# A change to a kernel

A Trainium2 kernel in Tile for eight cores. Each change is traced through the code before it is run; then its result is given, and at the end why.

## The reference

~~~python
import jax, jax.numpy as jnp
from jax import lax
import numpy as np
D_MODEL = 1024
BATCH = 1
SEQ = 1024
DEPTH = 1
MIX_WIDTH = D_MODEL
CONV_WIDTH = MIX_WIDTH // 2
CONV_GROUPS = 8
CONV_GROUP_DIM = CONV_WIDTH // CONV_GROUPS
CONV_K = 3
SB_WIDTH = MIX_WIDTH - CONV_WIDTH
SB_HEADS = 8
SB_HEAD_DIM = SB_WIDTH // SB_HEADS
Q_BLOCK = 128
PROJ_WIDTH = 3 * CONV_WIDTH + 3 * SB_WIDTH
N_GROUPS = 4
EXPERTS_PER_GROUP = 8
N_EXPERTS = N_GROUPS * EXPERTS_PER_GROUP
TOP_K = 2
D_EXPERT = D_MODEL // 2
DISPATCH_BLOCK = 256
EPS = 1e-6
kernel_name = "hymba_conv_stickbreak_hiermoe"
def rms_norm(x, g):
    xf = x.astype(jnp.float32)
    y = xf * lax.rsqrt(jnp.mean(xf * xf, axis=-1, keepdims=True) + EPS)
    return (y * g.astype(jnp.float32)).astype(x.dtype)
def short_conv_mixer(gate_b, gate_c, h, conv_w):
    u = gate_c * h
    T = u.shape[1]
    up = jnp.pad(u, ((0, 0), (CONV_K - 1, 0), (0, 0)))
    y = sum(conv_w[i] * up[:, i:i + T] for i in range(CONV_K))
    return gate_b * y
def stick_breaking_attention(q, k, v):
    S = q.shape[2]
    scale = 1.0 / float(np.sqrt(SB_HEAD_DIM))
    outs = []
    for blk in range(S // Q_BLOCK):
        t0 = blk * Q_BLOCK
        L = t0 + Q_BLOCK
        qb = q[:, :, t0:L].astype(jnp.float32)
        kb = k[:, :, :L].astype(jnp.float32)
        vb = v[:, :, :L].astype(jnp.float32)
        z = jnp.einsum('bhqd,bhkd->bhqk', qb, kb) * scale
        t_idx = t0 + jnp.arange(Q_BLOCK)[:, None]
        s_idx = jnp.arange(L)[None, :]
        mask = s_idx < t_idx
        log_keep = jnp.where(mask, jax.nn.log_sigmoid(-z), 0.0)
        shifted = jnp.concatenate([log_keep[..., 1:], jnp.zeros_like(log_keep[..., :1])], axis=-1)
        suffix = lax.cumsum(shifted, axis=3, reverse=True)
        A = jnp.where(mask, jnp.exp(jax.nn.log_sigmoid(z) + suffix), 0.0)
        outs.append(jnp.einsum('bhqk,bhkd->bhqd', A, vb).astype(v.dtype))
    return jnp.concatenate(outs, axis=2)
def hierarchical_moe(xn, w_group, b_group, w_expert, b_expert, w1, w3, w2):
    Bsz, T, D = xn.shape
    N = Bsz * T
    xf = xn.reshape(N, D)
    g_logits = (xf @ w_group).astype(jnp.float32) + b_group.astype(jnp.float32)
    g_prob = jax.nn.softmax(g_logits, axis=-1)
    g_idx = jnp.argmax(g_logits, axis=-1).astype(jnp.int32)
    p_g = jnp.take_along_axis(g_prob, g_idx[:, None], axis=-1)
    e_logits = ((xf @ w_expert).astype(jnp.float32) + b_expert.astype(jnp.float32)).reshape(N, N_GROUPS, EXPERTS_PER_GROUP)
    e_in_group = jnp.take_along_axis(e_logits, g_idx[:, None, None], axis=1)[:, 0]
    top_v, top_i = lax.top_k(e_in_group, TOP_K)
    gate = (p_g * jax.nn.softmax(top_v, axis=-1)).reshape(-1)
    eid = (g_idx[:, None] * EXPERTS_PER_GROUP + top_i).reshape(-1).astype(jnp.int32)
    tok = jnp.repeat(jnp.arange(N, dtype=jnp.int32), TOP_K)
    NK = N * TOP_K
    e_s, tok_s, gate_s = lax.sort((eid, tok, gate), num_keys=1)
    counts = jnp.bincount(eid, length=N_EXPERTS).astype(jnp.int32)
    start = jnp.cumsum(counts) - counts
    pcounts = (counts + DISPATCH_BLOCK - 1) // DISPATCH_BLOCK * DISPATCH_BLOCK
    pend = jnp.cumsum(pcounts)
    pstart = pend - pcounts
    dest = pstart[e_s] + jnp.arange(NK, dtype=jnp.int32) - start[e_s]
    n_blocks = -(-NK // DISPATCH_BLOCK) + N_EXPERTS
    P = n_blocks * DISPATCH_BLOCK
    buf_tok = jnp.full((P,), N, dtype=jnp.int32).at[dest].set(tok_s)
    buf_gate = jnp.zeros((P,), jnp.float32).at[dest].set(gate_s)
    blk_start = jnp.arange(n_blocks, dtype=jnp.int32) * DISPATCH_BLOCK
    blk_e = jnp.clip(jnp.searchsorted(pend, blk_start, side='right'), 0, N_EXPERTS - 1).astype(jnp.int32)
    x_pad = jnp.concatenate([xf, jnp.zeros((1, D), xf.dtype)], axis=0)
    xin = x_pad[buf_tok].reshape(n_blocks, DISPATCH_BLOCK, D)
    def expert_block(args):
        xb, e = args
        h = jax.nn.silu(xb @ w1[e]) * (xb @ w3[e])
        return h @ w2[e]
    y = lax.map(expert_block, (xin, blk_e)).reshape(P, D).astype(jnp.float32)
    out = jnp.zeros((N + 1, D), jnp.float32).at[buf_tok].add(y * buf_gate[:, None])[:N]
    return out.astype(xn.dtype).reshape(Bsz, T, D)
def setup_float32(seed: int = 0) -> dict:
    key = jax.random.key(0)
    ks = jax.random.split(key, 20)
    f32 = jnp.float32
    nrm = lambda k, shape, s: jax.random.normal(k, shape, f32) * s
    gain = lambda k, shape: 1.0 + 0.02 * jax.random.normal(k, shape, f32)
    return {
        "x": jax.random.normal(ks[0], (BATCH, SEQ, D_MODEL), f32),
        "norm_mix_w": gain(ks[1], (DEPTH, D_MODEL)),
        "w_in": nrm(ks[2], (DEPTH, D_MODEL, PROJ_WIDTH), D_MODEL ** -0.5),
        "conv_w": nrm(ks[3], (DEPTH, CONV_K, CONV_WIDTH), CONV_K ** -0.5),
        "q_norm_w": gain(ks[4], (DEPTH, SB_HEAD_DIM)),
        "k_norm_w": gain(ks[5], (DEPTH, SB_HEAD_DIM)),
        "group_norm_conv_w": gain(ks[6], (DEPTH, CONV_GROUPS, CONV_GROUP_DIM)),
        "group_norm_attn_w": gain(ks[7], (DEPTH, SB_HEADS, SB_HEAD_DIM)),
        "w_out": nrm(ks[8], (DEPTH, MIX_WIDTH, D_MODEL), MIX_WIDTH ** -0.5),
        "norm_ffn_w": gain(ks[9], (DEPTH, D_MODEL)),
        "w_group": nrm(ks[10], (DEPTH, D_MODEL, N_GROUPS), D_MODEL ** -0.5),
        "b_group": nrm(ks[11], (DEPTH, N_GROUPS), 0.01),
        "w_expert": nrm(ks[12], (DEPTH, D_MODEL, N_EXPERTS), D_MODEL ** -0.5),
        "b_expert": nrm(ks[13], (DEPTH, N_EXPERTS), 0.01),
        "w1": nrm(ks[14], (DEPTH, N_EXPERTS, D_MODEL, D_EXPERT), D_MODEL ** -0.5),
        "w3": nrm(ks[15], (DEPTH, N_EXPERTS, D_MODEL, D_EXPERT), D_MODEL ** -0.5),
        "w2": nrm(ks[16], (DEPTH, N_EXPERTS, D_EXPERT, D_MODEL), D_EXPERT ** -0.5),
    }
def reference_float32(x, norm_mix_w, w_in, conv_w, q_norm_w, k_norm_w, group_norm_conv_w, group_norm_attn_w, w_out, norm_ffn_w, w_group, b_group, w_expert, b_expert, w1, w3, w2):
    Bsz, S, _ = x.shape
    for l in range(DEPTH):
        xn = rms_norm(x, norm_mix_w[l])
        proj = xn @ w_in[l]
        c_b, c_c, c_h = jnp.split(proj[..., :3 * CONV_WIDTH], 3, axis=-1)
        q, k, v = jnp.split(proj[..., 3 * CONV_WIDTH:], 3, axis=-1)
        yc = short_conv_mixer(c_b, c_c, c_h, conv_w[l])
        yc = rms_norm(yc.reshape(Bsz, S, CONV_GROUPS, CONV_GROUP_DIM), group_norm_conv_w[l]).reshape(Bsz, S, CONV_WIDTH)
        to_heads = lambda t: t.reshape(Bsz, S, SB_HEADS, SB_HEAD_DIM)
        qh = rms_norm(to_heads(q), q_norm_w[l]).transpose(0, 2, 1, 3)
        kh = rms_norm(to_heads(k), k_norm_w[l]).transpose(0, 2, 1, 3)
        vh = to_heads(v).transpose(0, 2, 1, 3)
        ya = stick_breaking_attention(qh, kh, vh).transpose(0, 2, 1, 3)
        ya = rms_norm(ya, group_norm_attn_w[l]).reshape(Bsz, S, SB_WIDTH)
        x = x + jnp.concatenate([yc, ya], axis=-1) @ w_out[l]
        x = x + hierarchical_moe(rms_norm(x, norm_ffn_w[l]), w_group[l], b_group[l], w_expert[l], b_expert[l], w1[l], w3[l], w2[l])
    return x
_drawn_inputs = setup_float32
def setup_float32(seed=0):
    import zlib
    import numpy as np
    out = dict(_drawn_inputs(seed))
    spreads = {}
    factors = {'q_norm_w': 4.857,
     'k_norm_w': 4.541,
     'group_norm_conv_w': 3.256,
     'group_norm_attn_w': 3.355,
     'norm_ffn_w': 3.024,
     'b_group': 6.345,
     'b_expert': 5.432}
    for name, (base, spread) in spreads.items():
        noise = np.random.default_rng([zlib.crc32(name.encode()), seed]).standard_normal(out[name].shape)
        drawn = base * np.exp(spread * noise) if base else spread * noise
        out[name] = __import__('jax').numpy.asarray(drawn.astype(out[name].dtype))
    for name, factor in factors.items():
        out[name] = (out[name] * factor).astype(out[name].dtype)
    return out
def setup_inputs():
    return {k: jnp.asarray(v).astype(jnp.bfloat16) for k, v in setup_float32(0).items()}
def reference(**inputs):
    out = reference_float32(**{k: v.astype(jnp.float32) for k, v in inputs.items()})
    return jax.tree.map(lambda v: v.astype(jnp.bfloat16), out)
~~~

## The kernel

This version passes the check below. Parts that the changes do not touch are left out, as marked.

~~~python
import concourse.bass as bass
import concourse.tile as tile
from concourse import mybir
BF = mybir.dt.bfloat16
F32 = mybir.dt.float32
I32 = mybir.dt.int32
F16 = mybir.dt.float16
ALU = mybir.AluOpType
ACTF = mybir.ActivationFunctionType
AX = mybir.AxisListType
GROUPS = [list(range(8))]
EPS = 1e-6
C8 = ("core_a", "core_b", "hbm")
JT = 3
JC = JT * 128
def input_shard_spec():
    return {
        "conv_w": (None, None, C8),
        "group_norm_conv_w": (None, C8, None),
# ... lines 20 to 26 stand in the diff
    out = outs[0]
    x = ins["x"][0]
    w_in = ins["w_in"][0]
# ... lines 30 to 36 stand in the diff
    wp = wpool_cm.__enter__()
    front_cm = tc.sbuf_pool(name="front", bufs=1)
    fp = front_cm.__enter__()
    work_cm = tc.sbuf_pool(name="work", bufs=2)
    wk = work_cm.__enter__()
    win = fp.tile([128, 8, 384], BF, name="win")
    seg = [1536, 2048, 0, 512, 1024, 2560]
    xt = [fp.tile([128, 1024], BF, name="xt", bufs=4) for i in range(8)]
    rows = cp.tile([24, 128], BF, name="rows")
    brow = cp.tile([1, 512], BF, name="brow")
    nc.sync.dma_start(out=xt[0][:], in_=x[0:128, :])
    for s, b in enumerate(seg):
        nc.sync.dma_start(
            out=win[:, :, s * 64:(s + 1) * 64],
            in_=w_in[:, bass.ds(pid * 64 + b, 64)].rearrange("(k p) c -> p k c", p=128),
        )
    nc.scalar.dma_start(out=rows[0:8, :], in_=ins["norm_mix_w"][0].rearrange("(k p) -> k p", p=128))
    nc.scalar.dma_start(out=rows[8:16, :], in_=ins["norm_ffn_w"][0].rearrange("(k p) -> k p", p=128))
    nc.scalar.dma_start(out=rows[16:17, 0:64], in_=ins["group_norm_conv_w"][0])
    nc.scalar.dma_start(out=rows[16:17, 64:128], in_=ins["group_norm_attn_w"][0])
    nc.scalar.dma_start(out=brow[0:1, 0:64], in_=ins["conv_w"][0, 1:2, :])
    nc.scalar.dma_start(out=brow[0:1, 64:128], in_=ins["conv_w"][0, 0:1, :])
    nc.scalar.dma_start(out=brow[0:1, 128:192], in_=ins["conv_w"][0, 2:3, :])
    nc.scalar.dma_start(out=brow[0:1, 192:256], in_=ins["q_norm_w"][:, :])
    nc.scalar.dma_start(out=brow[0:1, 256:320], in_=ins["k_norm_w"][:, :])
    nc.scalar.dma_start(out=brow[0:1, 320:324], in_=ins["b_group"][:, :])
    nc.scalar.dma_start(out=brow[0:1, 324:356], in_=ins["b_expert"][:, :])
    for i in range(1, 8):
        nc.sync.dma_start(out=xt[i][:], in_=x[i * 128:(i + 1) * 128, :])
    wout = wp.tile([128, 8, 1024], BF, name="wout")
    nc.sync.dma_start(out=wout[0:64], in_=w_out[0:512, :].rearrange("(c p) d -> p c d", p=64))
    nc.sync.dma_start(out=wout[64:128], in_=w_out[512:1024, :].rearrange("(c p) d -> p c d", p=64))
    wr = cp.tile([128, 8, 36], BF, name="wr")
    nc.scalar.dma_start(out=wr[:, :, 0:4], in_=ins["w_group"][0].rearrange("(k p) c -> p k c", p=128))
    nc.scalar.dma_start(out=wr[:, :, 4:36], in_=ins["w_expert"][0].rearrange("(k p) c -> p k c", p=128))
    xown = cp.tile([128, 1024], BF, name="xown")
    nc.sync.dma_start(out=xown[:], in_=x[bass.ds(pid * 128, 128), :])
    w1s, w3s, w2s = [], [], []
    w13 = wp.tile([128, 8, 8, 512], BF, name="w13")
    for e in range(4):
        a = w13[:, 2 * e]
        b = w13[:, 2 * e + 1]
        w1s.append(a)
# ... lines 80 to 88 stand in the diff
    nc.gpsimd.memset(ob[:], 1.0)
    zf = cp.tile([128, 128], F32, name="zf")
    nc.gpsimd.memset(zf[:], 0.0)
    def diag(name, base, src, dt):
        t = cp.tile([128, 128], dt, name=name)
        nc.gpsimd.affine_select(out=t[:], in_=src[:], pattern=[[1, 128]], compare_op=ALU.not_equal,
                                fill=1.0, base=base, channel_multiplier=-1)
        return t
    identb = diag("identb", 0, zb, BF)
    identf = diag("identf", 0, zf, F32)
    S1 = diag("S1", -1, zb, BF)
    S2 = diag("S2", -2, zb, BF)
    E1 = diag("E1", 127, zb, BF)
    E2 = diag("E2", 126, zb, BF)
    maskb = cp.tile([128, 128], BF, name="maskb")
    nc.gpsimd.affine_select(out=maskb[:], in_=zb[:], pattern=[[-1, 128]], compare_op=ALU.is_gt,
                            fill=-30000.0, base=0, channel_multiplier=1)
    tri = cp.tile([128, 128], BF, name="tri")
    nc.gpsimd.affine_select(out=tri[:], in_=ob[:], pattern=[[1, 128]], compare_op=ALU.is_gt,
                            fill=0.0, base=0, channel_multiplier=-1)
    iota16 = cp.tile([128, JC], F16, name="iota16")
    nc.gpsimd.iota(iota16[:], pattern=[[1, JC]], base=0, channel_multiplier=0, allow_small_or_imprecise_dtypes=True)
    pidx = cp.tile([128, 1], F32, name="pidx")
    nc.gpsimd.iota(pidx[:], pattern=[[1, 1]], base=0, channel_multiplier=1, allow_small_or_imprecise_dtypes=True)
    tbase = cp.tile([128, 8], F32, name="tbase")
    nc.gpsimd.iota(tbase[:], pattern=[[128, 8]], base=0, channel_multiplier=0, allow_small_or_imprecise_dtypes=True)
    mhalf = cp.tile([128, 8], F32, name="mhalf")
    nc.gpsimd.memset(mhalf[:], -0.5)
    def rsq(dst, src):
        n = src.shape[-1]
        nc.gpsimd.tensor_tensor(out=dst, in0=src, in1=mhalf[:, 0:n], op=ALU.pow)
    ps_cm = tc.psum_pool(name="psA", bufs=1)
    pp = ps_cm.__enter__()
    vecs = cp.tile([128, 24], F32, name="vecs")
    pv = pp.tile([128, 512], F32, name="small")
    nc.tensor.matmul(pv[:, 0:17], rows[0:17, :], identb[0:17, 0:17], start=True, stop=True)
    nc.vector.tensor_copy(out=vecs[:, 0:17], in_=pv[:, 0:17])
    bc = cp.tile([128, 512], F32, name="bc")
    pb = pp.tile([128, 512], F32, name="small")
    nc.tensor.matmul(pb[:, 0:356], ob[0:1, :], brow[0:1, 0:356], start=True, stop=True)
    nc.vector.tensor_copy(out=bc[:, 0:356], in_=pb[:, 0:356])
    gqk = cp.tile([128, 64], F32, name="gqk")
    nc.vector.tensor_mul(out=gqk[:], in0=bc[:, 192:256], in1=bc[:, 256:320])
    w3c = bc[:, 0:192].rearrange("p (i c) -> p i c", i=3)
    gn = vecs[:, 16:17]
    Wh = fp.tile([128, 8, 384], BF, name="Wh")
    Wl = fp.tile([128, 8, 384], BF, name="Wl")
    for k in range(8):
        nc.scalar.activation(out=Wh[:, k], in_=win[:, k], func=ACTF.Copy, scale=vecs[:, k:k + 1])
        nc.vector.scalar_tensor_tensor(out=Wl[:, k], in0=win[:, k], scalar=vecs[:, k:k + 1], in1=Wh[:, k],
                                       op0=ALU.mult, op1=ALU.subtract)
    wrg = cp.tile([128, 8, 36], F32, name="wrg")
    for k in range(8):
        nc.gpsimd.tensor_scalar(out=wrg[:, k], in0=wr[:, k], scalar1=vecs[:, 8 + k:9 + k], scalar2=None, op0=ALU.mult)
    QKT = fp.tile([128, 3, 1024], BF, name="QKT")
    ytx = cp.tile([128, 8, 256], BF, name="ytx")
    yrx = cp.tile([128, 8, 256], BF, name="yrx")
    msx = fp.tile([128, 8], F32, name="msx")
    rstd = fp.tile([128, 8], F32, name="rstd")
    Ths, Tls, dvs = [], [], []
    for i in range(8):
        if i % 2 == 0:
            junk = wk.tile([128, 1024], BF, name="junk", bufs=1)
            nc.vector.tensor_tensor_reduce(out=junk[:], in0=xt[i][:], in1=xt[i][:], scale=1.0 / 1024, scalar=EPS,
                                           op0=ALU.mult, op1=ALU.add, accum_out=msx[:, i:i + 1])
        else:
            junk2 = wk.tile([128, 1024], BF, name="junk2", bufs=1)
            ms0 = wk.tile([128, 1], F32, name="ms0")
            nc.scalar.activation(out=junk2[:], in_=xt[i][:], func=ACTF.Square, scale=1.0 / 32, accum_out=ms0[:])
            nc.gpsimd.tensor_scalar(out=msx[:, i:i + 1], in0=ms0[:], scalar1=EPS, scalar2=None, op0=ALU.add)
        rsq(rstd[:, i:i + 1], msx[:, i:i + 1])
        pT = pp.tile([128, 8, 128], BF, name="pT")
        for k in range(8):
            nc.tensor.transpose(pT[:, k], xt[i][:, k * 128:(k + 1) * 128], identb[:])
        xT = wk.tile([128, 8, 128], BF, name="xT")
        nc.vector.tensor_copy(out=xT[:], in_=pT[:])
        pj = pp.tile([128, 384], F32, name="pj")
        for k in range(8):
            nc.tensor.matmul(pj[:], xT[:, k], Wh[:, k], start=(k == 0), stop=False)
            nc.tensor.matmul(pj[:], xT[:, k], Wl[:, k], start=False, stop=(k == 7))
        pr = wk.tile([128, 576], F32, name="pr")
        nc.scalar.activation(out=pr[:, 0:384], in_=pj[:], func=ACTF.Copy, scale=rstd[:, i:i + 1])
        st = wk.tile([128, 2], F32, name="st")
        sq = wk.tile([128, 64], F32, name="sq")
        nc.vector.tensor_tensor_reduce(out=sq[:], in0=pr[:, 0:64], in1=pr[:, 0:64], scale=1.0 / 64, scalar=EPS,
                                       op0=ALU.mult, op1=ALU.add, accum_out=st[:, 0:1])
        sq2 = wk.tile([128, 64], F32, name="sq2")
        nc.vector.tensor_tensor_reduce(out=sq2[:], in0=pr[:, 64:128], in1=pr[:, 64:128], scale=1.0 / 64, scalar=EPS,
                                       op0=ALU.mult, op1=ALU.add, accum_out=st[:, 1:2])
# ... lines 178 to 180 left out
        nc.gpsimd.tensor_scalar(out=qn[:], in0=pr[:, 0:64], scalar1=rqk[:, 0:1], scalar2=None, op0=ALU.mult)
        kn = wk.tile([128, 64], F32, name="kn")
        nc.vector.scalar_tensor_tensor(out=kn[:], in0=pr[:, 64:128], scalar=rqk[:, 1:2], in1=gqk[:],
                                       op0=ALU.mult, op1=ALU.mult)
# ... lines 185 to 192 left out
        for a in range(3):
            nc.tensor.transpose(pq[:, a], qk[:, a], identb[:])
        nc.scalar.copy(out=QKT[:, :, i * 128:(i + 1) * 128], in_=pq[:])
        u = wk.tile([128, 64], F32, name="u")
        nc.gpsimd.tensor_mul(out=u[:], in0=pr[:, 192:256], in1=pr[:, 256:320])
        nc.gpsimd.tensor_mul(out=pr[:, 384:576].rearrange("p (i c) -> p i c", i=3), in0=w3c,
                             in1=u[:].unsqueeze(1).broadcast_to([128, 3, 64]))
        Th = fp.tile([128, 192], BF, name=f"Th{i % 3}")
        Tl = fp.tile([128, 192], BF, name=f"Tl{i % 3}")
        nc.gpsimd.tensor_copy(out=Th[:], in_=pr[:, 320:512])
        nc.gpsimd.tensor_sub(out=Tl[:], in0=pr[:, 320:512], in1=Th[:])
        sh = pp.tile([128, 128], F32, name="small")
        nc.tensor.matmul(sh[:], S1[:], Th[:, 0:128], start=True, stop=False)
        if i > 0:
            nc.tensor.matmul(sh[:], E1[:], Ths[-1][:, 0:128], start=False, stop=False)
            nc.tensor.matmul(sh[:], E1[:], Tls[-1][:, 0:128], start=False, stop=False)
            nc.tensor.matmul(sh[:, 64:128], E2[:], Ths[-1][:, 128:192], start=False, stop=False, skip_group_check=True)
            nc.tensor.matmul(sh[:, 64:128], E2[:], Tls[-1][:, 128:192], start=False, stop=False, skip_group_check=True)
        nc.tensor.matmul(sh[:, 64:128], S2[:], Th[:, 128:192], start=False, stop=False, skip_group_check=True)
        nc.tensor.matmul(sh[:, 64:128], S2[:], Tl[:, 128:192], start=False, stop=False, skip_group_check=True)
        nc.tensor.matmul(sh[:], S1[:], Tl[:, 0:128], start=False, stop=True)
        Ths.append(Th)
        Tls.append(Tl)
        dvf = wk.tile([128, 64], F32, name="dvf")
        nc.vector.tensor_sub(out=dvf[:], in0=sh[:, 0:64], in1=pr[:, 320:384])
        dv = fp.tile([128, 2, 64], BF, name=f"dv{i}")
        nc.gpsimd.tensor_copy(out=dv[:, 0], in_=dvf[:])
        nc.gpsimd.tensor_sub(out=dv[:, 1], in0=dvf[:], in1=dv[:, 0])
        dvs.append(dv)
        yn = wk.tile([128, 128], F32, name="yn")
        yc = wk.tile([128, 64], F32, name="yc")
        nc.vector.tensor_add(out=yc[:], in0=sh[:, 64:128], in1=pr[:, 512:576])
        nc.gpsimd.tensor_mul(out=yc[:], in0=yc[:], in1=pr[:, 128:192])
        sc = wk.tile([128, 2], F32, name="sc")
        sq3 = wk.tile([128, 64], F32, name="sq3")
        nc.vector.tensor_tensor_reduce(out=sq3[:], in0=yc[:], in1=yc[:], scale=1.0 / 64, scalar=EPS,
                                       op0=ALU.mult, op1=ALU.add, accum_out=sc[:, 0:1])
        rc = wk.tile([128, 2], F32, name="rc")
        rsq(rc[:, 0:1], sc[:, 0:1])
        nc.gpsimd.tensor_scalar(out=yn[:, 0:64], in0=yc[:], scalar1=rc[:, 0:1], scalar2=None, op0=ALU.mult)
        n = (i + 1) * 128
        chunks = [(512, n), (0, 512)] if n > 512 else [(0, n)]
        Pt = wk.tile([128, 1024], F32, name="Pt")
        hi = wk.tile([128, 1024], BF, name="hi")
        lo = wk.tile([128, 1024], BF, name="lo")
        for ci, (lo_k, hi_k) in enumerate(chunks):
            m = hi_k - lo_k
            z = pp.tile([128, 512], F32, name="z")
            qs = QKT[:, 0, i * 128:(i + 1) * 128]
            dg = (hi_k == n)
            nc.tensor.matmul(z[:, 0:m], qs, QKT[:, 1, lo_k:hi_k], start=True, stop=False)
            if dg:
                nc.tensor.matmul(z[:, m - 128:m], identb[:], maskb[:], start=False, stop=False, skip_group_check=True)
            nc.tensor.matmul(z[:, 0:m], qs, QKT[:, 2, lo_k:hi_k], start=False, stop=True)
            kap = wk.tile([128, 512], F32, name="kap")
            nc.scalar.activation(out=kap[:, 0:m], in_=z[:, 0:m], func=ACTF.Sigmoid, scale=-0.125)
            init = 1.0 if ci == 0 else Pt[:, hi_k:hi_k + 1]
            nc.vector.tensor_tensor_scan(out=Pt[:, lo_k:hi_k][:, ::-1], data0=kap[:, 0:m][:, ::-1],
                                         data1=kap[:, 0:m][:, ::-1], initial=init, op0=ALU.mult, op1=ALU.bypass)
            pt = pp.tile([128, 512], F32, name="pt")
            for kb in range(m // 128):
                nc.tensor.transpose(pt[:, kb * 128:(kb + 1) * 128], Pt[:, lo_k + kb * 128:lo_k + (kb + 1) * 128], identf[:])
            nc.scalar.activation(out=hi[:, lo_k:hi_k], in_=pt[:, 0:m], func=ACTF.Copy, bias=-1.0)
            nc.vector.scalar_tensor_tensor(out=lo[:, lo_k:hi_k], in0=pt[:, 0:m], scalar=1.0, in1=hi[:, lo_k:hi_k],
                                           op0=ALU.subtract, op1=ALU.subtract)
        o = pp.tile([128, 64], F32, name="o")
        kbs = [kb for (a, b) in chunks for kb in range(a // 128, b // 128)]
        for t, kb in enumerate(kbs):
            hs = hi[:, kb * 128:(kb + 1) * 128]
            nc.tensor.matmul(o[:], hs, dvs[kb][:, 0], start=(t == 0), stop=False)
            nc.tensor.matmul(o[:], hs, dvs[kb][:, 1], start=False, stop=False)
            nc.tensor.matmul(o[:], lo[:, kb * 128:(kb + 1) * 128], dvs[kb][:, 0], start=False, stop=(t == len(kbs) - 1))
        jo = wk.tile([128, 64], F32, name="jo")
        nc.scalar.activation(out=jo[:], in_=o[:], func=ACTF.Square, scale=0.125, accum_out=sc[:, 1:2])
        nc.gpsimd.tensor_scalar(out=sc[:, 1:2], in0=sc[:, 1:2], scalar1=EPS, scalar2=None, op0=ALU.add)
        rsq(rc[:, 1:2], sc[:, 1:2])
        nc.vector.tensor_scalar(out=yn[:, 64:128], in0=o[:], scalar1=rc[:, 1:2], scalar2=None, op0=ALU.mult)
        py = pp.tile([128, 128], F32, name="small")
        nc.tensor.transpose(py[:], yn[:], identf[:])
        nc.scalar.activation(out=ytx[:, i, 0:128], in_=py[:], func=ACTF.Copy, scale=gn)
        nc.vector.scalar_tensor_tensor(out=ytx[:, i, 128:256], in0=py[:], scalar=gn, in1=ytx[:, i, 0:128],
                                       op0=ALU.mult, op1=ALU.subtract)
    ps_cm.__exit__(None, None, None)
# ... lines 276 to 283 stand in the diff
    mp = mid_cm.__enter__()
    psb_cm = tc.psum_pool(name="psB", bufs=1)
    pq = psb_cm.__enter__()
    xp = pq.tile([128, 1024], F32, name="xp")
    for h in range(2):
        for r in range(8):
# ... lines 290 to 299 stand in the diff
        nc.vector.tensor_add(out=x1[:, sl], in0=xp[:, sl], in1=xown[:, sl])
        nc.scalar.activation(out=jk[:, sl], in_=x1[:, sl], func=ACTF.Square, scale=1.0 / 32, accum_out=ss2[:, h:h + 1])
        pT2 = pq.tile([128, 4, 128], F32, name=f"pT2_{h}")
        for k in range(4):
            nc.tensor.transpose(pT2[:, k], x1[:, (4 * h + k) * 128:(4 * h + k + 1) * 128], identf[:])
        if h == 0:
            nc.vector.tensor_copy(out=x1T[:, 0:4], in_=pT2[:])
        else:
            nc.scalar.copy(out=x1T[:, 4:8], in_=pT2[:])
    for k in range(8):
        nc.tensor.matmul(pl[:], x1T[:, k], wrg[:, k], start=(k == 0), stop=(k == 7))
    ms2 = mp.tile([128, 1], F32, name="ms2")
    nc.vector.scalar_tensor_tensor(out=ms2[:], in0=ss2[:, 0:1], scalar=EPS, in1=ss2[:, 1:2], op0=ALU.add, op1=ALU.add)
    r2 = mp.tile([128, 1], F32, name="r2")
    rsq(r2[:], ms2[:])
# ... lines 315 to 321 stand in the diff
    lg = mp.tile([128, 36], F32, name="lg")
    nc.vector.scalar_tensor_tensor(out=lg[:], in0=pl[:], scalar=r2[:, 0:1], in1=bc[:, 320:356], op0=ALU.mult, op1=ALU.add)
    gmx = mp.tile([128, 1], F32, name="gmx")
    nc.vector.tensor_reduce(out=gmx[:], in_=lg[:, 0:4], axis=AX.X, op=ALU.max)
    gs = mp.tile([128, 4], F32, name="gs")
    nc.vector.tensor_scalar(out=gs[:], in0=lg[:, 0:4], scalar1=gmx[:, 0:1], scalar2=None, op0=ALU.subtract)
    gmask = mp.tile([128, 4], F32, name="gmask")
    nc.vector.tensor_scalar(out=gmask[:], in0=gs[:], scalar1=0.0, scalar2=None, op0=ALU.is_ge)
    sg1 = mp.tile([128, 4], F32, name="sg1")
    nc.scalar.activation(out=sg1[:], in_=gs[:], func=ACTF.Sigmoid)
    sg2 = mp.tile([128, 4], F32, name="sg2")
    nc.scalar.activation(out=sg2[:], in_=gs[:], func=ACTF.Sigmoid, scale=-1.0)
    nc.vector.reciprocal(out=sg2[:], in_=sg2[:])
    gx = mp.tile([128, 4], F32, name="gx")
    gsum = mp.tile([128, 1], F32, name="gsum")
    nc.vector.tensor_tensor_reduce(out=gx[:], in0=sg1[:], in1=sg2[:], scale=1.0, scalar=0.0, op0=ALU.mult, op1=ALU.add,
                                   accum_out=gsum[:])
    pg = mp.tile([128, 1], F32, name="pg")
    nc.vector.reciprocal(out=pg[:], in_=gsum[:])
    gneg = mp.tile([128, 4], F32, name="gneg")
    nc.vector.tensor_scalar(out=gneg[:], in0=gmask[:], scalar1=1.0, scalar2=1e30, op0=ALU.subtract, op1=ALU.mult)
    elm = mp.tile([128, 4, 8], F32, name="elm")
    nc.vector.tensor_tensor(out=elm[:], in0=lg[:, 4:36].rearrange("p (g e) -> p g e", g=4),
                            in1=gneg[:].unsqueeze(2).broadcast_to([128, 4, 8]), op=ALU.add)
    mx8 = mp.tile([128, 8], F32, name="mx8")
    nc.vector.max(out=mx8[:], in_=elm[:].rearrange("p g e -> p (g e)"))
    vs = mp.tile([128, 1], F32, name="vs")
    nc.vector.scalar_tensor_tensor(out=vs[:], in0=mx8[:, 0:1], scalar=-1.0, in1=mx8[:, 1:2], op0=ALU.mult, op1=ALU.subtract)
    sel = mp.tile([128, 32], F32, name="sel")
    elf = elm[:].rearrange("p g e -> p (g e)")
    nc.vector.tensor_scalar(out=sel[:], in0=elf, scalar1=mx8[:, 1:2], scalar2=pg[:, 0:1], op0=ALU.is_ge, op1=ALU.mult)
    elc = mp.tile([128, 32], F32, name="elc")
    nc.vector.tensor_scalar(out=elc[:], in0=elf, scalar1=-1e4, scalar2=None, op0=ALU.max)
    ge = mp.tile([128, 32], F32, name="ge")
    nc.scalar.activation(out=ge[:], in_=elc[:], func=ACTF.Sigmoid, scale=2.0, bias=vs[:, 0:1])
    itx = mp.tile([128, 8, 8], F32, name="itx")
    irx = mp.tile([128, 8, 8], F32, name="irx")
    nc.vector.memset(itx[:], 0.0)
    nc.vector.tensor_tensor(out=itx[:, :, 0:4], in0=ge[:].rearrange("p (s e) -> p s e", s=8),
                            in1=sel[:].rearrange("p (s e) -> p s e", s=8), op=ALU.mult)
# ... lines 362 to 369 stand in the diff
    info = mp.tile([128, 8, 8], F32, name="info")
    nc.vector.tensor_copy(out=info[:], in_=irx[:])
    mk = mp.tile([128, 8, 5], BF, name="mk")
    nc.vector.tensor_scalar(out=mk[:], in0=info[:, :, 0:5], scalar1=0.0, scalar2=None, op0=ALU.is_gt)
    ppos = pq.tile([128, 8, 5], F32, name="ppos")
    mkf = mk[:].rearrange("p t c -> p (t c)")
    nc.tensor.matmul(ppos[:].rearrange("p t c -> p (t c)"), zb[:], mkf, start=True, stop=False)
    for t in range(7):
        nc.tensor.matmul(ppos[:, t + 1:8, :], ob[:], mk[:, t:t + 1, :].broadcast_to([128, 7 - t, 5]),
                         start=False, stop=False, skip_group_check=True)
    nc.tensor.matmul(ppos[:].rearrange("p t c -> p (t c)"), tri[:], mkf, start=False, stop=True)
    pos = mp.tile([128, 8, 5], F32, name="pos")
    mneg = mp.tile([128, 8, 5], F32, name="mneg")
    nc.vector.tensor_scalar(out=mneg[:], in0=mk[:], scalar1=1.0, scalar2=-2000.0, op0=ALU.subtract, op1=ALU.mult)
    nc.vector.tensor_tensor(out=pos[:], in0=ppos[:], in1=mneg[:], op=ALU.add)
    tokc = mp.tile([128, 8, 2], BF, name="tokc")
    nc.gpsimd.tensor_copy(out=tokc[:, :, 0:1].rearrange("p t o -> p (t o)"), in_=tbase[:])
    nc.gpsimd.tensor_copy(out=tokc[:, :, 1:2].rearrange("p t o -> p (t o)"), in_=pidx[:, 0:1].broadcast_to([128, 8]))
    cols = mp.tile([128, 5, 8, 6], BF, name="cols")
    nc.gpsimd.tensor_copy(out=cols[:, :, :, 0:2], in_=tokc[:].unsqueeze(1).broadcast_to([128, 5, 8, 2]))
    for e in range(4):
        nc.vector.tensor_copy(out=cols[:, e, :, 2], in_=info[:, :, e])
        nc.vector.tensor_sub(out=cols[:, e, :, 3], in0=info[:, :, e], in1=cols[:, e, :, 2])
# ... lines 393 to 403 stand in the diff
    for t in range(8):
        nc.gpsimd.tensor_scalar(out=OHG[:, t], in0=iota16[:], scalar1=pos[:, t, 4:5], scalar2=None, op0=ALU.is_equal)
    meta = mp.tile([128, 4, 6], F32, name="meta")
# ... lines 407 to 413 stand in the diff
            nc.tensor.matmul(pm[:], OH[:, e, t], cols[:, e, t], start=(t == 0), stop=(t == 7))
        nc.vector.tensor_copy(out=meta[:, e], in_=pm[:])
        nc.vector.tensor_tensor(out=smeta[:, e], in0=meta[:, e, 0:6:2], in1=meta[:, e, 1:6:2], op=ALU.add)
        nc.vector.tensor_copy(out=mi[:, e:e + 1], in_=smeta[:, e, 0:1])
# ... lines 418 to 445 stand in the diff
    psb_cm.__exit__(None, None, None)
    ex_cm = tc.sbuf_pool(name="ex", bufs=2)
    ep = ex_cm.__enter__()
# ... lines 449 to 496 stand in the diff
~~~

## The check

Each version is built for the chip and then run in the instruction-level simulator with its race detector on. The run must end, and the outputs must be finite and agree with the reference within bounds. A version can fail by a data race, a semaphore race, a deadlock, NaN or inf, wrong values, a read of memory that it has not written, or a refusal by the build. The simulator fills memory that was never written with NaN and refuses most reads of bytes that still belong to an earlier tile. Tile gives a tile its slot at its first write; tiles of one tag take their slots in the order in which the code first writes them, while other ready work may be reordered; a deadlock over slots is found when the kernel is built. The race detector takes semaphore waits and drains, with what follows from them, as order. Queue order serves between TensorE's matmuls and transposes, except in the row-tile case below; on another engine it does not order a compute instruction's write after an earlier compute instruction's read, whatever the distance. It also counts as data races, when nothing orders them, two engines on one PSUM bank and 32-partition quadrant, reads included; two matmuls from different row tiles of one tiling mode into one bank and quadrant; and two Pool instructions in which different Q7 cores both read or both write the same 16 partitions, the cores being counted from each operand's start partition. A wait on an engine's compute instruction covers its earlier compute instructions. Most reads of SBUF or PSUM bytes last written under another tensor's name are refused, padding included.

## Change 1, to the kernel above

~~~diff
--- before.py
+++ after.py
@@ -20,7 +20,7 @@
         "group_norm_attn_w": (None, C8, None),
         "w1": (None, C8, None, None),
         "w3": (None, C8, None, None),
-        "w2": (None, C8, None, None),
+        "w2": (None, ("core_a", "core_b"), None, "hbm"),
     }
 def kernel(tc, ins, outs):
     nc = tc.nc
@@ -30,7 +30,6 @@
     w_out = ins["w_out"][0]
     pid = nc.sync.partition_id()
     xh_dram = nc.dram_tensor("xh_all", [1024, 1024], BF)
-    const = tc.alloc_pool if False else None
     cpool_cm = tc.sbuf_pool(name="const", bufs=1)
     cp = cpool_cm.__enter__()
     wpool_cm = tc.sbuf_pool(name="weights", bufs=1)
@@ -80,9 +79,8 @@
         w3s.append(b)
         nc.sync.dma_start(out=a, in_=ins["w1"][0, e].rearrange("(k p) h -> p k h", p=128))
         nc.sync.dma_start(out=b, in_=ins["w3"][0, e].rearrange("(k p) h -> p k h", p=128))
-    for e in range(4):
-        c = wp.tile([128, 4, 1024], BF, name=f"w2_{e}")
-        w2s.append(c)
+    w2t = wp.tile([128, 8, 4, 512], BF, name="w2t")
+    pidv = nc.vector.partition_id()
     zb = cp.tile([128, 128], BF, name="zb")
     nc.gpsimd.memset(zb[:], 0.0)
     ob = cp.tile([128, 128], BF, name="ob")
@@ -276,8 +274,8 @@
     with tc.collective(replica_groups=GROUPS, shared_outs=[yrx[:]], sems=1) as cc:
         inc = cc.remote_dma_broadcast_einops(yrx[:], ytx[:], remote_sem=cc.sems[0], rearrange="R p S f -> S p R f")
         cc.wait_inc(cc.sems[0], inc, acquire=[yrx[:]])
-    for e in range(4):
-        nc.sync.dma_start(out=w2s[e][:], in_=ins["w2"][0, e].rearrange("(k p) h -> p k h", p=128))
+    for e in range(8):
+        nc.sync.dma_start(out=w2t[:, e], in_=ins["w2"][0, e].rearrange("(k p) h -> p k h", p=128))
     work_cm.__exit__(None, None, None)
     front_cm.__exit__(None, None, None)
     mid_cm = tc.sbuf_pool(name="mid", bufs=1)
@@ -290,10 +288,11 @@
             for l in range(2):
                 nc.tensor.matmul(xp[:, h * 512:(h + 1) * 512], yrx[:, r, l * 128:(l + 1) * 128],
                                  wout[:, r, h * 512:(h + 1) * 512], start=(r == 0 and l == 0), stop=(r == 7 and l == 1))
-    x1 = mp.tile([128, 1024], F32, name="x1")
+    X1A = mp.tile([128, 2112], F32, name="X1A")
+    x1 = X1A[:, 0:1024]
+    x1T = X1A[:, 1024:2048].rearrange("p (k t) -> p k t", k=8)
     ss2 = mp.tile([128, 2], F32, name="ss2")
     jk = mp.tile([128, 1024], BF, name="jk")
-    x1T = mp.tile([128, 8, 128], F32, name="x1T")
     pl = pq.tile([128, 36], F32, name="pl")
     for h in range(2):
         sl = slice(h * 512, (h + 1) * 512)
@@ -315,7 +314,7 @@
     rms2 = mp.tile([128, 1], F32, name="rms2")
     nc.vector.reciprocal(out=rms2[:], in_=r2[:])
     xh = mp.tile([128, 1024], BF, name="xh")
-    nc.vector.tensor_scalar(out=xh[:], in0=x1[:], scalar1=r2[:, 0:1], scalar2=None, op0=ALU.mult)
+    nc.vector.tensor_scalar(out=xh[:], in0=x1, scalar1=r2[:, 0:1], scalar2=None, op0=ALU.mult)
     with tc.collective(replica_groups=GROUPS, shared_outs=[xh_dram[:]], sems=1) as cc:
         inc = cc.remote_dma_broadcast_einops(xh_dram[:], xh[:], remote_sem=cc.sems[0], repeat="R p f -> S (R p) f")
         cc.wait_inc(cc.sems[0], inc, acquire=[xh_dram[:]])
@@ -362,8 +361,8 @@
     nc.vector.tensor_copy(out=itx[:, :, 4:5].rearrange("p (g b) o -> p g (b o)", g=4),
                           in_=gmask[:].unsqueeze(2).broadcast_to([128, 4, 2]))
     nc.vector.tensor_copy(out=itx[:, :, 5:6].rearrange("p s o -> p (s o)"), in_=rms2[:, 0:1].broadcast_to([128, 8]))
-    for s in range(0, 8, 2):
-        nc.vector.tensor_copy(out=itx[:, s, 6:7], in_=rms2[:])
+    for s in range(1, 8, 2):
+        nc.vector.memset(itx[:, s, 6:7], 1.0)
     with tc.collective(replica_groups=GROUPS, shared_outs=[irx[:]], sems=1) as cc:
         inc = cc.remote_dma_broadcast_einops(irx[:], itx[:], remote_sem=cc.sems[0], rearrange="R p S f -> S p R f")
         cc.wait_inc(cc.sems[0], inc, acquire=[irx[:]])
@@ -393,11 +392,12 @@
         nc.gpsimd.tensor_copy(out=cols[:, e, :, 4], in_=pos[:, :, 4])
         nc.gpsimd.tensor_sub(out=cols[:, e, :, 5], in0=pos[:, :, 4], in1=cols[:, e, :, 4])
     nc.gpsimd.memset(cols[:, 4, :, 2], 1.0)
-    nc.gpsimd.tensor_copy(out=cols[:, 4, :, 4], in_=info[:, :, 6])
-    nc.gpsimd.tensor_sub(out=cols[:, 4, :, 5], in0=info[:, :, 6], in1=cols[:, 4, :, 4])
+    nc.gpsimd.tensor_copy(out=cols[:, 4, :, 4], in_=info[:, :, 5])
+    nc.gpsimd.tensor_sub(out=cols[:, 4, :, 5], in0=info[:, :, 5], in1=cols[:, 4, :, 4])
     nc.gpsimd.memset(cols[:, 4, :, 3], 0.0)
-    OH = mp.tile([128, 4, 8, 128], BF, name="OH")
-    OHG = mp.tile([128, 8, JC], BF, name="OHG")
+    OHA = mp.tile([128, 4096 + 8 * JC], BF, name="OHA")
+    OH = OHA[:, 0:4096].rearrange("p (e t s) -> p e t s", e=4, t=8)
+    OHG = OHA[:, 4096:].rearrange("p (t s) -> p t s", t=8)
     for e in range(4):
         for t in range(8):
             nc.vector.tensor_scalar(out=OH[:, e, t], in0=iota16[:, 0:128], scalar1=pos[:, t, e:e + 1], scalar2=None, op0=ALU.is_equal)
@@ -407,7 +407,13 @@
     mi = mp.tile([128, 4], I32, name="mi")
     smeta = mp.tile([128, 4, 3], F32, name="smeta")
     Xg = [mp.tile([128, 1024], BF, name=f"Xg{e}") for e in range(4)]
-    Wc = [mp.tile([128, JC], BF, name=f"Wc{e}") for e in range(4)]
+    hx = [mp.tile([128, 516], BF, name=f"hx{e}") for e in range(4)]
+    hr = [wout[:].rearrange("p c d -> p (c d)")[:, 0:4128].rearrange("p (r f) -> p r f", r=8),
+          OHA[:, 0:4128].rearrange("p (r f) -> p r f", r=8)]
+    hr.append(X1A[:, 0:2064].bitcast(BF).rearrange("p (r f) -> p r f", r=8))
+    hr.append(mp.tile([128, 8, 516], BF, name="hr3")[:])
+    hs = [mp.tile([128, 2, 516], BF, name=f"hs{e}") for e in range(4)]
+    Wc = [mp.tile([128, JC], BF, name=f"Wc{e}") for e in range(8)]
     for e in range(4):
         pm = pq.tile([128, 6], F32, name="pm")
         for t in range(8):
@@ -418,28 +424,31 @@
         nc.gpsimd.indirect_dma_start(out=Xg[e][:], out_offset=None, in_=xh_dram[:],
                                      in_offset=bass.IndirectOffsetOnAxis(ap=mi[:, e:e + 1], axis=0),
                                      bounds_check=1023, oob_is_err=False)
-        nc.vector.tensor_scalar(out=Wc[e][:], in0=iota16[:], scalar1=smeta[:, e, 2:3], scalar2=smeta[:, e, 1:2],
-                                op0=ALU.is_equal, op1=ALU.mult)
+        nc.vector.tensor_copy(out=hx[e][:, 512:516].bitcast(F32), in_=smeta[:, e, 1:3])
     gm = mp.tile([128, JT, 6], F32, name="gm")
     gsm = mp.tile([128, JT, 3], F32, name="gsm")
     gi = mp.tile([128, JT], I32, name="gi")
     sidx = mp.tile([128, JT], I32, name="sidx")
     sidf = mp.tile([128, JT], F32, name="sidf")
     srx = mp.tile([128, 8, JT], I32, name="srx")
-    xj = [mp.tile([128, 1024], BF, name=f"xj{j}") for j in range(JT)]
+    gif = mp.tile([128, JT], F32, name="gif")
+    xj = [mp.tile([128, 512], BF, name=f"xj{j}") for j in range(JT)]
+    xh_half = xh_dram[:].rearrange("t (h f) -> (t h) f", h=2)
     for j in range(JT):
         pm = pq.tile([128, 6], F32, name="pm")
         for t in range(8):
             nc.tensor.matmul(pm[:], OHG[:, t, j * 128:(j + 1) * 128], cols[:, 4, t], start=(t == 0), stop=(t == 7))
         nc.vector.tensor_copy(out=gm[:, j], in_=pm[:])
         nc.vector.tensor_tensor(out=gsm[:, j], in0=gm[:, j, 0:6:2], in1=gm[:, j, 1:6:2], op=ALU.add)
-        nc.vector.tensor_copy(out=gi[:, j:j + 1], in_=gsm[:, j, 0:1])
+        nc.vector.scalar_tensor_tensor(out=gif[:, j:j + 1], in0=gsm[:, j, 0:1], scalar=2.0, in1=info[:, 0, 6:7],
+                                       op0=ALU.mult, op1=ALU.add)
+        nc.vector.tensor_copy(out=gi[:, j:j + 1], in_=gif[:, j:j + 1])
         nc.vector.tensor_scalar(out=sidf[:, j:j + 1], in0=gsm[:, j, 1:2], scalar1=1.0, scalar2=-4096.0, op0=ALU.subtract, op1=ALU.mult)
         nc.vector.tensor_add(out=sidf[:, j:j + 1], in0=sidf[:, j:j + 1], in1=gsm[:, j, 0:1])
         nc.vector.tensor_copy(out=sidx[:, j:j + 1], in_=sidf[:, j:j + 1])
-        nc.gpsimd.indirect_dma_start(out=xj[j][:], out_offset=None, in_=xh_dram[:],
+        nc.gpsimd.indirect_dma_start(out=xj[j][:], out_offset=None, in_=xh_half,
                                      in_offset=bass.IndirectOffsetOnAxis(ap=gi[:, j:j + 1], axis=0),
-                                     bounds_check=1023, oob_is_err=False)
+                                     bounds_check=2047, oob_is_err=False)
     with tc.collective(replica_groups=GROUPS, shared_outs=[srx[:]], sems=1) as cc:
         inc = cc.remote_dma_broadcast_einops(srx[:], sidx[:], remote_sem=cc.sems[0], repeat="R p f -> S p R f")
         cc.wait_inc(cc.sems[0], inc, acquire=[srx[:]])
@@ -449,48 +458,61 @@
     psc_cm = tc.psum_pool(name="psC", bufs=1)
     pc = psc_cm.__enter__()
     gfb = vecs[:, 8:16].unsqueeze(2).broadcast_to([128, 8, 128])
-    hT = [mp.tile([128, 4, 128], BF, name=f"hT{e}") for e in range(4)]
+    prx = w13[:, 0:3].rearrange("p j k h -> p j (k h)")
+    prs = [prx[:, j].rearrange("p (r f) -> p r f", r=8) for j in range(JT)]
+    w2b = [w2t[:, e] for e in range(8)]
+    with tc.collective(replica_groups=GROUPS, shared_outs=hr, sems=4) as cc:
+        for e in range(4):
+            pg_ = pc.tile([128, 8, 128], BF, name="t")
+            for k in range(8):
+                nc.tensor.transpose(pg_[:, k], Xg[e][:, k * 128:(k + 1) * 128], identb[:])
+            xgT = ep.tile([128, 8, 128], BF, name="xgT")
+            nc.vector.tensor_tensor(out=xgT[:], in0=pg_[:], in1=gfb, op=ALU.mult)
+            pa = pc.tile([128, 4, 128], F32, name="a")
+            pb2 = pc.tile([128, 4, 128], F32, name="b")
+            for w, ps in ((w1s[e], pa), (w3s[e], pb2)):
+                for m in range(4):
+                    for k in range(8):
+                        nc.tensor.matmul(ps[:, m], w[:, k, m * 128:(m + 1) * 128], xgT[:, k], start=(k == 0), stop=(k == 7))
+            sa = ep.tile([128, 4, 128], BF, name="sa")
+            nc.scalar.activation(out=sa[:], in_=pa[:], func=ACTF.Silu)
+            nc.vector.tensor_tensor(out=hx[e][:, 0:512].rearrange("p (m t) -> p m t", m=4), in0=sa[:], in1=pb2[:], op=ALU.mult)
+            inc = cc.remote_dma_broadcast_einops(hr[e], hx[e][:], remote_sem=cc.sems[e], repeat="R p f -> S p R f")
+            cc.wait_inc(cc.sems[e], inc, acquire=[hr[e]])
+    pbuf = [mp.tile([128, 512], BF, name=f"pbuf{j}") for j in range(JT)]
+    Ys = []
+    pair0 = pidv // 2 * 2
     for e in range(4):
-        pg_ = pc.tile([128, 8, 128], BF, name="t")
-        for k in range(8):
-            nc.tensor.transpose(pg_[:, k], Xg[e][:, k * 128:(k + 1) * 128], identb[:])
-        xgT = ep.tile([128, 8, 128], BF, name="xgT")
-        nc.vector.tensor_tensor(out=xgT[:], in0=pg_[:], in1=gfb, op=ALU.mult)
-        pa = pc.tile([128, 4, 128], F32, name="a")
-        pb2 = pc.tile([128, 4, 128], F32, name="b")
-        for w, ps in ((w1s[e], pa), (w3s[e], pb2)):
+        nc.vector.tensor_copy(out=hs[e][:], in_=hr[e][:, bass.ds(pair0, 2), :])
+        for s in range(2):
+            sm = hs[e][:, s, 512:516].bitcast(F32)
+            nc.vector.tensor_scalar(out=Wc[2 * e + s][:], in0=iota16[:], scalar1=sm[:, 1:2], scalar2=sm[:, 0:1],
+                                    op0=ALU.is_equal, op1=ALU.mult)
+            py = pc.tile([128, 512], F32, name="y", bufs=2)
             for m in range(4):
-                for k in range(8):
-                    nc.tensor.matmul(ps[:, m], w[:, k, m * 128:(m + 1) * 128], xgT[:, k], start=(k == 0), stop=(k == 7))
-        sa = ep.tile([128, 4, 128], F32, name="sa")
-        nc.scalar.activation(out=sa[:], in_=pa[:], func=ACTF.Silu)
-        nc.vector.tensor_tensor(out=hT[e][:], in0=sa[:], in1=pb2[:], op=ALU.mult)
-    pbuf = mp.tile([128, JT, 1024], BF, name="pbuf")
-    prx = w13[:, 0:6].rearrange("p a k h -> p (a k h)").rearrange("p (r f) -> p r f", r=8)
-    for h in range(2):
-        sl = slice(h * 512, (h + 1) * 512)
-        cmb = [pc.tile([128, 512], F32, name=f"cmb{j}") for j in range(JT)]
-        for e in range(4):
-            py = pc.tile([128, 512], F32, name="y")
-            for m in range(4):
-                nc.tensor.matmul(py[:], hT[e][:, m], w2s[e][:, m, sl], start=(m == 0), stop=(m == 3))
-            Y = ep.tile([128, 512], BF, name="Y")
-            nc.scalar.copy(out=Y[:], in_=py[:])
-            for j in range(JT):
-                nc.tensor.matmul(cmb[j][:], Wc[e][:, j * 128:(j + 1) * 128], Y[:], start=(e == 0), stop=(e == 3))
+                nc.tensor.matmul(py[:], hs[e][:, s, m * 128:(m + 1) * 128], w2b[4 * s + e][:, m], start=(m == 0), stop=(m == 3))
+            Y = Xg[e][:, s * 512:(s + 1) * 512]
+            nc.scalar.copy(out=Y, in_=py[:])
+            Ys.append(Y)
+    out2 = out[0]
+    prev = None
+    with tc.collective(replica_groups=GROUPS, shared_outs=[t for t in prs], sems=JT) as cc:
         for j in range(JT):
-            nc.vector.scalar_tensor_tensor(out=pbuf[:, j, sl], in0=xj[j][:, sl], scalar=gsm[:, j, 2:3], in1=cmb[j][:],
+            cmb = pc.tile([128, 512], F32, name="cmb", bufs=2)
+            for q in range(8):
+                nc.tensor.matmul(cmb[:], Wc[q][:, j * 128:(j + 1) * 128], Ys[q], start=(q == 0), stop=(q == 7))
+            nc.vector.scalar_tensor_tensor(out=pbuf[j][:], in0=xj[j][:], scalar=gsm[:, j, 2:3], in1=cmb[:],
                                            op0=ALU.mult, op1=ALU.add)
-    with tc.collective(replica_groups=GROUPS, shared_outs=[prx], sems=1) as cc:
-        inc = cc.remote_dma_broadcast_einops(prx, pbuf[:].rearrange("p j f -> p (j f)"), remote_sem=cc.sems[0], repeat="R p f -> S p R f")
-        cc.wait_inc(cc.sems[0], inc, acquire=[prx])
-    out2 = out[0]
-    for g in range(4):
-        for j in range(JT):
-            fin = ep.tile([128, 1024], BF, name="fin")
-            sl = slice(j * 1024, (j + 1) * 1024)
-            nc.vector.tensor_add(out=fin[:], in0=prx[:, 2 * g, sl], in1=prx[:, 2 * g + 1, sl])
-            nc.gpsimd.indirect_dma_start(out=out2, out_offset=bass.IndirectOffsetOnAxis(ap=srx[:, 2 * g, j:j + 1], axis=0),
-                                         in_=fin[:], in_offset=None, bounds_check=1023, oob_is_err=False)
-    for cm in (psc_cm, ex_cm, psb_cm if False else mid_cm, wpool_cm, cpool_cm):
+            inc = cc.remote_dma_broadcast_einops(prs[j], pbuf[j][:], remote_sem=cc.sems[j], repeat="R p f -> S p R f")
+            cc.wait_inc(cc.sems[j], inc, acquire=[prs[j]])
+    ws = []
+    for j in range(JT):
+        for g in range(4):
+            wi = nc.gpsimd.indirect_dma_start(out=out2, out_offset=bass.IndirectOffsetOnAxis(ap=srx[:, 2 * g, j:j + 1], axis=0),
+                                              in_=prx[:, j, g * 1024:(g + 1) * 1024], in_offset=None, bounds_check=1023,
+                                              oob_is_err=False)
+            for p in ws:
+                tc.declare_no_dep(wi.ins, p.ins, reason="the rows of two tiles are disjoint")
+            ws.append(wi)
+    for cm in (psc_cm, ex_cm, mid_cm, wpool_cm, cpool_cm):
         cm.__exit__(None, None, None)
~~~

### Trace

1. The hunks in order.
   - `w2` is sharded by pair over experts and by `hbm` over columns.
   - A dead line goes. `w2t` [128,8,4,512] replaces four `w2_e` tiles, and `pidv` is read on Vector.
   - Eight `w2` loads replace four.
   - `x1` and `x1T` become views of `X1A`.
   - `itx` column 6 becomes a parity flag, and the residual scale is taken from column 5.
   - `OH` and `OHG` become views of `OHA`.
   - `hx`, `hr`, `hs` and eight `Wc` are added. Gate and slot are packed as fp32 in `hx[e][:, 512:516]`.
   - The gather of `xj` takes half rows.
   - The tail broadcasts hidden activations with 4 semaphores, applies `w2` over the pair's eight experts, broadcasts `pbuf` with 3 semaphores, and scatters under `declare_no_dep`.

2. Sharding. Is `w2b[4 * s + e]` the right expert? Per core w2 holds experts 8·pair to 8·pair+7, [8,512,512]. Core 2·pair+s computes w1 experts 4·(2·pair+s)+e, which is local index 4s+e. For s=1, e=3 that is 7. The loads give [128,4,512] per expert, which matches. The index is right.

3. Parity. `memset(itx[:], 0.0)` comes first, then odd `s` gets 1.0. "R p S f -> S p R f" delivers slice S to core S, so `info[:, 0, 6:7]` is 0 on even cores and 1 on odd ones. `gi` = 2·token + half, and `xh_half` has 2048 rows of 512. Token 1023 on an odd core gives 2047, the bound. An empty slot gives row 0 or 1, which is written. Column 5 holds `rms2` for all eight slices, so each core adds the residual for its own half only.

4. Views. `X1A` has 2112 fp32. `x1` takes 0:1024 and `x1T` 1024:2048. `X1A[:, 0:2064].bitcast(BF)` gives 4128 = 8·516 elements. `OHA` has 4096+3072 elements; `OHA[:, 0:4128]` covers all of `OH` and 32 elements of `OHG`. The wout view takes 4128 of 8192. Each is refilled by a full broadcast under the same tile name before `hs` is copied, so no unwritten bytes are read. Could a peer write these early? They are listed in `shared_outs`, so earlier readers are tracked on the same tile. The local `OHG` matmuls precede in code.

5. `prs` lies in `w13[:, 0:3]`. Could a peer's `pbuf` arrive while a core still reads w1[0], w3[0] or w1[1]? A peer's `pbuf` needs `hs` for all four `e`, each after `wait_inc(cc.sems[e]...)`, which counts this core's own `hx[e]`. `hx[1]` follows the Vector multiply that reads `sa` (ScalarE's Silu of `pa`) and `pb2`, and those follow the matmuls on w13[0..3]. The peer's write is therefore ordered behind these reads.

6. PSUM in `psC`: t 1 bank (8·128·2 = 2048 bytes), a 1, b 1, y 2, cmb 2. That makes 7 of 8. The groups m=0..3 in `pa` are sequential and complete one after another, as rule 2 on the skill's PSUM page needs for disjoint columns. No overlap arises.

7. SBUF sum, with 32-byte rounding.
   - Weights: 16384+65536+32768 = 114688.
   - Const: the printed tiles sum to 19840, ytx and yrx 4096 each among them.
   - Mid: through `cols` 15392, OHA 14336, meta/mi/smeta 192, Xg 8192, hx 4·1056 = 4224, hr3 8256, hs 4·2080 = 8320, Wc 8·768 = 6144, small ones 384, xj 3072, pbuf 3072; total 71584.
   - Ex: 2·(2048+1024) = 6144.
   - Altogether 212256, against about 212,800, the ≈208 KiB of the Trainium skill's SBUF page. These pools fit with about 550 bytes to spare.

8. Combine. `Ys` is appended in the order 2e+s, and `Wc[2 * e + s]` takes the same index. sm[:,1:2] is smeta column 2 (slot) and sm[:,0:1] is column 1 (gate), as in the removed line. `Y` overwrites `Xg[e]` after its transposes, a tracked write-after-read. In `prs[j]`, ranks 2g and 2g+1 lie adjacent, so `g*1024` gives both column halves of one group. `pair0` runs 0, 2, 4, 6 and reaches at most row 8.

9. Scatters. Are rows disjoint without dependencies? A token has one group and one slot in it. Slots 0–127, 128–255 and 256–383 fall to j=0,1,2. An empty slot gives index 4096, above 1023, and is dropped. The twelve scatters write disjoint rows, so the removed order is not needed.

10. The packed fp32. `nc.vector.tensor_copy(out=hs[e][:], in_=hr[e][:, bass.ds(pair0, 2), :])` reads all 516 columns as bf16, including the four holding fp32 halves. Do those halves survive? A slot below 512 has low half 0 or 0x8000, which is 0 or -0.0 in bf16 and harmless. The gate is hi+lo of two bf16 values, exact in fp32. Its low half is lo in units of hi's last place.

11. Low half for a gate, by cases (for lo at hi's own binade).
    - lo positive at 0x7F80 gives the bf16 pattern of +inf.
    - lo negative with magnitude up to 0x80 gives 0x10000−|lo|, from 0xFF80 to 0xFFFF: -inf or NaN.
    - Each interval is about 1/512 of the range, and 1024 tokens with two experts give 2048 gates over the cores. About eight non-finite bf16 reads and writes can be expected.

    The skill's Vector page says compute is FP32 and a stream element is converted on load; raw bits pass only in bit-vector mode, which a bf16 `tensor_copy` with no such op is not stated to use.

12. Effect on values. If a NaN is canonicalised, only the gate's low 16 bits change, a relative error below 2^-7. That is tolerable on a few tokens, so final outputs would stay finite and near. What remains is a non-finite result from a Vector instruction on the way, at `hs`, which the listed checks can catch. Whether the simulator tests every instruction's float output is not printed.

13. Weighing. Indexing, space, banks, remote ordering and scatter disjointness close. The riskiest access is the bf16 copy of packed fp32 gates, which with about eight expected patterns produces inf or NaN in `hs[e][:, :, 512:516]`. The forecast is a failure by a non-finite value met at that copy, with a sizeable chance of passing if only outputs are tested.

Verdict before the run: it produces NaN or inf (chance of passing: 46 in 100).

### Result

The version produced NaN or inf.

~~~text
concourse.bass_interp.WorkerFailure: Worker process crashed during simulation: 7 (exit code 1), 8 (exit code 1)
Worker 7 raised bass_rust.NonfiniteError: hx0_1533 has 1 nonfinite elements, 0.0015140503875968993%
(The other workers' errors are in this exception's `raised`, and on stderr.)
~~~

## Trying a fix

Steps 10 and 11 found it: the low half of a packed fp32 gate can be inf or NaN as bf16. The message meets it earlier, in `hx0`: 1 element of 128·516 = 66048 is 0.001514%. Four bf16 values, `meta[:, e, 2:6]`, carry both sums exactly.

~~~diff
--- before.py
+++ after.py
@@ -425,5 +425,5 @@
                                      in_offset=bass.IndirectOffsetOnAxis(ap=mi[:, e:e + 1], axis=0),
                                      bounds_check=1023, oob_is_err=False)
-        nc.vector.tensor_copy(out=hx[e][:, 512:516].bitcast(F32), in_=smeta[:, e, 1:3])
+        nc.vector.tensor_copy(out=hx[e][:, 512:516], in_=meta[:, e, 2:6])
     gm = mp.tile([128, JT, 6], F32, name="gm")
     gsm = mp.tile([128, JT, 3], F32, name="gsm")
@@ -482,9 +482,11 @@
     pbuf = [mp.tile([128, 512], BF, name=f"pbuf{j}") for j in range(JT)]
     Ys = []
+    hgs = mp.tile([128, 4, 2, 2], F32, name="hgs")
     pair0 = pidv // 2 * 2
     for e in range(4):
         nc.vector.tensor_copy(out=hs[e][:], in_=hr[e][:, bass.ds(pair0, 2), :])
+        nc.vector.tensor_tensor(out=hgs[:, e], in0=hs[e][:, :, 512:516:2], in1=hs[e][:, :, 513:516:2], op=ALU.add)
         for s in range(2):
-            sm = hs[e][:, s, 512:516].bitcast(F32)
+            sm = hgs[:, e, s]
             nc.vector.tensor_scalar(out=Wc[2 * e + s][:], in0=iota16[:], scalar1=sm[:, 1:2], scalar2=sm[:, 0:1],
                                     op0=ALU.is_equal, op1=ALU.mult)
~~~

Columns 512 to 515 now hold gate high, gate low, slot high and slot low as finite bf16 numbers, and the fp32 add on the receiver restores the former gate and slot. `hgs` takes 64 bytes of the about 550 that step 7 leaves. The failed run stopped at `hx0`, so the second broadcast, the reused tiles and the scatters under `declare_no_dep` are untested and may hide a race. Chance of passing: 70 in 100.

The patched version passed the check.

The patched version passed; it was not run on a chip. The run confirms that numeric bf16 parts satisfy the check, and that what the stop at `hx0` left untested, the tail and its scatters included, passes. The patch cures the fault: no column of `hx` holds reinterpreted bits. It gives up no overlap and no part of the change, adding only one small add per `e` and the tile `hgs`.

## Why change 1 failed

The deciding rule, a test of the values that an access reads, here `hx0` read as bf16, comes from the message. Before the change gate and slot stayed in fp32 `smeta` on their own core.

The Trainium skill's Vector engine page has streams converted through fp32, so on a chip the `hs` copy might canonicalise a NaN, altering only the gate's low 16 bits. The gates should then stay finite and close, which is inferred.

The trace in hindsight. The forecast was right in its kind. Steps 10 and 11 decided it, and their rate holds: 1/512 twice over 2048 gates gives eight.

Step 12 is false in "at `hs`", and step 13 in "met at that copy": the message names `hx0`, which is written and sent before any `hs` exists. Step 10's "units of hi's last place" is also wrong: the unit is the fp32 last place in hi's binade, 2^-16 of the last place of hi as bf16. In step 8 the last row read is 7; 8 is only the exclusive bound.

The sums in steps 6 and 7 hold. Step 4's answer on early peer writes rests on how `shared_outs` is treated, which no printed line shows; the patched version, which reuses those tiles, ran without a race. The failing run answers step 12's doubt only in part: more than the outputs is tested, but it does not show that every instruction's result is.

To carry over. When a change packs the bits of another dtype into a tile of a float dtype, work out whether any piece can be an inf or NaN pattern of that dtype, as the low halves of fp32 gates can in bf16, and look at the first access that uses those columns in the tile's declared dtype.
